# A change to a kernel

A Trainium2 kernel in raw Bass for eight cores. Each change is traced through the code before it is run; then its result is given, and at the end why.

## The inputs

From the reference program:

~~~python
D_MODEL = 1024
BATCH = 4
SEQ = 4096
DEPTH = 1
D_MIX = 2 * D_MODEL
D_POOL = D_MIX // 2
D_MLSTM = D_MIX - D_POOL
POOL_WINDOWS = (2, 4, 8, 16)
N_POOL_GROUPS = len(POOL_WINDOWS)
POOL_GROUP_DIM = D_POOL // N_POOL_GROUPS
N_HEADS = 4
HEAD_DIM = D_MLSTM // N_HEADS
QKV_BLOCK = 4
N_QKV_BLOCKS = D_MLSTM // QKV_BLOCK
CONV_WIDTH = 5
CHUNK = 128
N_DIRS = 2
EPS = 1e-6
NEG_INF = -1e30
def setup_inputs(seed: int = 0) -> dict:
    key = jax.random.key(seed)
    ks = jax.random.split(key, 20)
    nrm = jax.random.normal
    f32 = jnp.float32
    x = nrm(ks[0], (BATCH, SEQ, D_MODEL), f32)
    norm_in_g = 1.0 + 0.1 * nrm(ks[1], (DEPTH, D_MODEL), f32)
    w_in = nrm(ks[2], (DEPTH, D_MODEL, 2 * D_MIX), f32) * D_MODEL ** -0.5
    pool_w = nrm(ks[3], (DEPTH, N_POOL_GROUPS, POOL_GROUP_DIM, POOL_GROUP_DIM), f32) * POOL_GROUP_DIM ** -0.5
    pool_scale = 1.0 + 0.1 * nrm(ks[4], (DEPTH, D_POOL), f32)
    conv_w = nrm(ks[5], (DEPTH, CONV_WIDTH, D_MLSTM), f32) * CONV_WIDTH ** -0.5
    conv_b = 0.01 * nrm(ks[6], (DEPTH, D_MLSTM), f32)
    w_q = nrm(ks[7], (DEPTH, N_QKV_BLOCKS, QKV_BLOCK, QKV_BLOCK), f32) * QKV_BLOCK ** -0.5
    w_k = nrm(ks[8], (DEPTH, N_QKV_BLOCKS, QKV_BLOCK, QKV_BLOCK), f32) * QKV_BLOCK ** -0.5
    w_v = nrm(ks[9], (DEPTH, N_QKV_BLOCKS, QKV_BLOCK, QKV_BLOCK), f32) * QKV_BLOCK ** -0.5
    w_gates = nrm(ks[10], (DEPTH, N_DIRS, 3 * D_MLSTM, 2 * N_HEADS), f32) * (3 * D_MLSTM) ** -0.5
    b_i = 0.1 * nrm(ks[11], (DEPTH, N_DIRS, N_HEADS), f32)
    b_f = jnp.linspace(3.0, 6.0, N_HEADS, dtype=f32) + 0.1 * nrm(ks[12], (DEPTH, N_DIRS, N_HEADS), f32)
    b_gates = jnp.concatenate([b_i, b_f], axis=-1)
    mh_norm_w = 1.0 + 0.1 * nrm(ks[13], (DEPTH, D_MLSTM), f32)
    skip_w = 1.0 + 0.1 * nrm(ks[14], (DEPTH, D_MLSTM), f32)
    w_out = nrm(ks[15], (DEPTH, D_MIX, D_MODEL), f32) * D_MIX ** -0.5
    norm_out_g = 1.0 + 0.1 * nrm(ks[16], (D_MODEL,), f32)
    return {"x": x, "norm_in_g": norm_in_g, "w_in": w_in, "pool_w": pool_w, "pool_scale": pool_scale,
            "conv_w": conv_w, "conv_b": conv_b, "w_q": w_q, "w_k": w_k, "w_v": w_v,
            "w_gates": w_gates, "b_gates": b_gates, "mh_norm_w": mh_norm_w, "skip_w": skip_w,
            "w_out": w_out, "norm_out_g": norm_out_g}
~~~

## The kernel

This version passes the check below. Parts that the changes do not touch are left out, as marked.

~~~python
import numpy as np
import concourse.bass as bass
import concourse.mybir as mybir
from concourse.bass_utils import run_bass_kernel_spmd
F32 = mybir.dt.float32
BF16 = mybir.dt.bfloat16
AF = mybir.ActivationFunctionType
ALU = mybir.AluOpType
D = 1024
SEQ = 4096
NOWN = 2048
EPS = 1e-6
POOL_WINDOWS = (2, 4, 8, 16)
BAND_AT = [0, 130, 262, 398]
BAND_END_AT = [542, 671, 801, 933]
N_BAND = 1072
N_TPE = 9
def merged(*lists):
    placed = []
    for n, elements in enumerate(lists):
        total = sum(w for w, _ in elements) or 1.0
        at = 0.0
        for j, (w, steps) in enumerate(elements):
            placed.append((at / total, n, j, steps))
            at += w
    placed.sort(key=lambda p: p[:3])
    return [s for p in placed for s in p[3]]
def x_list(tiles):
    out = []
    for x in tiles:
        ahead = [("xstat", x + 2)] if x + 2 < 32 and x not in (3, 4) else []
        if x == 5:
            out += [(1.0, [("xstat", 5)]), (1.0, [("xstat", 6)])]
        turn = [("xT", x), ("uTd" if x % 2 else "uTa", x)] if x < N_TPE else [("xtr", x)]
        more = [("xdma", x + 3)] if 5 <= x + 3 < 32 else []
        out.append((1.0, [("xn", x)] + ahead))
        out.append((1.0, turn + more + ([("utst", x // 4)] if x % 4 == 3 and x >= 15 else [])))
    return out
def a_list(b):
    out = [(0.0, [("edge", 0)] if b == 0 else [("halo", b)] + ([("edge", 7)] if b == 7 else []))]
    if b == 0:
        for cc in range(8):
            out.append((2.0, [("mx", 0, cc), ("mxh", cc)]))
            if cc >= 1:
                out.append((1.1, [("conv", 0, cc - 1)]))
        out.append((1.1, [("conv", 0, 7)]))
        return out
    for cc in range(8):
        out.append((1.7, [("mx", b, cc)] + ([("wld", "mz")] if b == 7 and cc == 7 else [])))
    for cc in range(8):
        out.append((1.1, [("conv", b, cc)]))
    if b >= 4:
        out.append((0.0, [("cst", b)]))
        for cc in range(8):
            out.append((0.25, [("q", b, cc)]))
        out.append((0.0, [("qst", b)]))
    return out
def kv_list(T):
    return [(0.5, [("vt", T, 0)]), (0.5, [("vt", T, 1), ("va1", T)] + ([("vrst", T)] if T >= 16 else []))]
def scan_list(d, T, kv=()):
    upd = T != (31 if d == 0 else 16)
    out = [(0.6, [("S", 0, T), ("srst", T), ("ctst", T)])] + list(kv) if d == 0 else []
    def u(h):
        return [("U", d, T, h), ("X", d, T, h)] if upd else []
    def cb(h):
        return [("cb", d, T, h)] if upd else []
    def ev(h):
        return [("hf", T, h)] if d == 0 else [("ho", T, h)]
    out.append((0.8, [("B", d, T, 0)]))
    out.append((1.4, [("dn", d, T, 0)] + u(0)))
    out.append((1.4, ev(0) + ev(1) + cb(0) + u(1)))
    out.append((0.8, cb(1) + [("B", d, T, 1)]))
    out.append((1.4, [("dn", d, T, 1)] + u(2)))
    out.append((1.4, ev(2) + ev(3) + cb(2) + u(3)))
    out.append((0.1, cb(3) + ([("hfst", T)] if d == 0 and T < 30 else [])))
    return out
def b_list(b):
    out = [(2.0, [("ct", T) for T in range(4 * b, 4 * b + 4)] + [("gate", b), ("gb1", b)]), (3.5, [("gexp", b), ("gln", b)])]
    if b < 4:
        out += [(2.0, [("suf", b)]), (0.8, [("gc", b), ("gz", b)]), (1.0, [("gx", b)])]
        for T in range(4 * b, 4 * b + 4):
            out += kv_list(T)
        out.append((0.8, []))
        for h in range(4):
            out.append((1.0, [("UU", b, h), ("X1", b, h)] + ([("cb", 0, 15, h)] if b == 3 else [])))
        return out
    out += [(0.8, [("gc", b), ("gz", b)]), (1.0, [("gx", b)])]
    out += kv_list(4 * b)
    for T in range(4 * b, 4 * b + 4):
        out += scan_list(0, T, kv_list(T + 1) if T % 4 != 3 else ())
        if b == 7 and T < 31:
            out.append((0.0, [("wld", "out", T - 28)]))
    return out
def px_elements(T):
    return [(1.75, [("px", T, 0)]), (1.75, [("px", T, 1)])]
def bulk_list(p):
    first, second = px_elements(2 * p + 1), px_elements(2 * p) if p >= 8 else []
    if p == 15:
        return first + second + [(1.75, [("mz", p, j)]) for j in range(4)]
    out = first + [(1.75, [("pz", p + 1, 0)]), (1.75, [("pz", p + 1, 1)])]
    out += [(0.35, [("band", p + 1, 0)]), (1.75, [("pz", p + 1, 2)]), (0.35, [("band", p + 1, 1)]), (1.75, [("pz", p + 1, 3)])]
    if p == 7:
        return out + [(0.35, [("band", 8, 2)]), (0.35, [("band", 8, 3)])]
    out += [(0.0, ([("wld", "out", 3)] if p == 14 else []) + [("ldu", p - 1)]), (0.35, [("band", p + 1, 2)]), second[0], (0.35, [("band", p + 1, 3)]), second[1]]
    return out + [(1.75, [("mz", p, j)]) for j in range(4)]
def fa_list(T):
    return [(2.5, [("bn", T)]), (2.0, [("rs", T)]), (0.5, [("nm", T)]), (2.5, [("hn", T)]), (0.5, [("sct", T)]),
            (1.5, [("hT", T), ("ymt", T)]), (5.0, [("ym", T)])]
def fb_list(T):
    return [(3.5, [("wo", T, 0), ("oo", T, 0)]), (4.5, [("wo", T, 1), ("oo", T, 1)]), (1.5, [("osq", T)]), (1.0, [("os", T)]),
            (1.0, [("outt", T), ("outst", T)])]
def fold_lists(b):
    if b == 0:
        return [(0.3, [("bdt", i)]) for i in range(32)] + [(0.3, [("fold", cc)]) for cc in range(8)] + [(0.3, [("foldev",)])]
    if b == 1:
        return [(1.5, [("aq", h), ("aqev", h)]) for h in range(2)] + [(0.5, [("ldpw",)])]
    if b == 2:
        return [(1.0, [("pws", g)]) for g in range(4)] + [(1.0, [("pfold", i)]) for i in range(4)]
    if b == 3:
        return [(1.0, [("pfold", i)]) for i in range(4, 16)]
    return []
WEIGHTS_AT = {2: [("wld", "pxT")], 4: [("wld", "pz")]}
def order():
    steps = [("xdma", x) for x in range(5)] + [("cd", 0), ("xstat", 0), ("cd", 1), ("xstat", 1), ("cd", 2)]
    for x in range(5):
        steps += [s for _, e in x_list([x]) for s in e] + {0: [("cd", 3)], 1: [("wld", "mx")], 2: [("cd", 4)]}.get(x, [])
    for b in range(8):
        steps += WEIGHTS_AT.get(b, [])
        steps += merged(a_list(b), b_list(b - 1) if b > 0 else [], x_list([x for x in range(4 * b + 5, 4 * b + 9) if x < 32]),
                        fold_lists(b))
        if b == 7:
            steps += [("ldu", 14)]
    bulk = []
    for p in range(14, 6, -1):
        bulk += bulk_list(p)
    share = sum(w for w, _ in bulk) / 16
    steps += merged(b_list(7), bulk_list(15))
    steps += [("ldx", 30), ("ldx", 29)]
    for T in range(31, 15, -1):
        if T >= 17:
            steps += [("ldc", T - 1), ("ldqv", T - 1)]
        if T == 30:
            steps += [("ldx", 31)]
        if 16 <= T <= 28:
            steps += [("ldx", T)]
        if T == 30:
            steps += [("ldh", 29)]
        if 17 <= T <= 29:
            steps += [("ldh", T - 1)]
        part, w = [], 0.0
        while bulk and (w + bulk[0][0] / 2 <= share * 1.001 or T == 16):
            part.append(bulk.pop(0))
            w += part[-1][0]
        steps += merged(scan_list(1, T) + ([(6.0, [])] if T <= 17 else []), fa_list(T + 1) if T < 31 else [], fb_list(T + 2) if 16 < T < 30 else [], part)
    steps += merged(fa_list(16) + [(3.0, [])], fb_list(18) + fb_list(17)) + [s for _, e in fb_list(16) for s in e]
    return steps
def mm_drain(st):
    kind = st[0]
    return {"xT": ("dve", "uTd") if kind == "xT" and st[1] % 2 else ("act", "uTa"), "mx": ("act", "mx"),
            "conv": ("act", "conv"), "q": ("dve", "q"), "gate": ("dve", "gb1"), "gc": ("act", "gx"), "vt": ("dve", "vt"), "S": ("dve", "SR"), "px": ("act", "px"),
            "pz": ("act", "pz"), "mz": ("act", "mz"), "band": ("dve", "band"), "hT": ("dve", "ymt"), "wo": ("dve", "oo"),
            "aq": ("dve", "aqev"), "pfold": ("act", "pfold")}.get(kind)
class Plan:
    def __init__(self, steps):
        self.steps = steps
        self.nth, self.total = {}, {}
        self.use, self.freed = {}, {"mm": [], "pd": [], "bb": []}
        for st in steps:
            self.total[st[0]] = self.total.get(st[0], 0) + 1
            assert st not in self.nth, st
            self.nth[st] = self.total[st[0]]
            if st[0] == "S":
                self.nth[("SR",) + st[1:]] = self.nth[st]
            kind = st[0]
            if kind == "fold" and st[1] == 0:
                self.take("pd", ("fold",), "dve", ("foldev",))
            elif mm_drain(st):
# ... lines 178 to 181 left out
            elif kind == "U":
                self.take("pd", st, "dve", ("X",) + st[1:])
            elif kind == "B" and st[1] == 0:
                self.take("bb", st, "act", ("hf", st[2], 2 * st[3] + 1))
            elif kind == "B":
                self.take("bb", st, "dve", ("ho", st[2], 2 * st[3] + 1))
    def take(self, ring, st, engine, drain):
        self.use[st] = len(self.freed[ring])
        self.freed[ring].append((engine, drain))
class Lane:
    def __init__(self, name, eng, sems, plan):
        self.name, self.eng, self.sems, self.plan = name, eng, sems, plan
        self.seen = {}
    def wait_ge(self, sem, n):
        if n > self.seen.get(sem, 0):
            self.eng.wait_ge(self.sems[sem], n)
            self.seen[sem] = n
    def after(self, engine, *step):
        self.wait_ge(engine + "_" + step[0], self.plan.nth[step])
class Sems(dict):
    def __init__(self, nc):
        super().__init__()
        self.nc = nc
    def __missing__(self, name):
        self[name] = self.nc.alloc_semaphore(name="s_" + name)
        return self[name]
class K:
    pass
def bank_free(pe, ring, depth, st):
    u = pe.plan.use[st]
    if u >= depth:
        engine, drain = pe.plan.freed[ring][u - depth]
        pe.after(engine, *drain)
def mm(lane, k, *st):
    return k.MM[lane.plan.use[st] % 4]
def build_program():
    nc = bass.Bass("TRN2", target_bir_lowering=False)
    k = K()
    def din(name, shape, dt=F32):
        return nc.dram_tensor(name, shape, dt, kind="ExternalInput").ap()
    k.xl = din("xl", [SEQ, D])
    k.w_in = din("w_in", [D, 4 * D])
    k.w_pxT = din("w_pxT", [D, D])
    k.w_out = din("w_out", [2 * D, D])
    k.pool_w = din("pool_w", [1024, 256])
    k.w4 = din("w4", [128, 32 * 4])
# ... lines 228 to 233 left out
    k.bands = din("bands", [128, N_BAND])
    k.out = nc.dram_tensor("out", [NOWN, D], F32, kind="ExternalOutput").ap()
    def dscr(name, shape, dt):
        return nc.dram_tensor(name, shape, dt, kind="Internal").ap()
# ... lines 238 to 246 left out
    def area(size):
        o = at[0]
        at[0] += (size + 31) // 32 * 32
        return o
    def sb(name, shape, dt, offset):
        return nc.alloc_sbuf_tensor_at("sb_" + name, shape, dt, offset=offset)
    def fresh(name, shape, dt):
        n = 1
        for s in shape[1:]:
            n *= s
        return sb(name, shape, dt, area(n * (4 if dt == F32 else 2)))
    o_wmx = area(16384)
    k.WMX = sb("w_mx", [128, 8, D], BF16, o_wmx)
    k.WMZ = sb("w_mz", [128, 8, D], BF16, o_wmx)
    k.WPX = fresh("w_px", [128, 8, D], BF16)
    k.WPZ = fresh("w_pz", [128, 8, D], BF16)
# ... lines 263 to 265 left out
    k.BND = fresh("bnd", [128, N_BAND], BF16)
# ... lines 267 to 300 left out
    k.PWS = sb("pws", [128, 8, 256], BF16, o_cb + 12288)
    o = area(18944)
    k.G_IN = sb("g_in", [128, D], F32, o)
    k.CD = sb("cd", [128, 40, 128], BF16, o + 4096)
# ... lines 305 to 316 left out
    k.WO = sb("w_out", [128, 16, D], BF16, o)
# ... lines 318 to 331 left out
    k.WPXT = sb("w_pxt", [128, 8, D], BF16, o)
# ... lines 333 to 341 left out
    k.MM = [nc.alloc_psum_tensor(f"ps_mm{i}", [128, 512], F32) for i in range(4)]
    k.BB = nc.alloc_psum_tensor("ps_bb", [128, 2, 512], F32)
    k.PD = nc.alloc_psum_tensor("ps_pd", [128, 2, 512], F32)
# ... lines 345 to 353 left out
    for i in range(3):
        nc.sync.wait_ge(sems[f"outst{i}"], 16 * len([T for T in range(16, 32) if T % 3 == i]))
    return nc
def nth_of(T, ring):
    return len([t for t in range(16, T + 1) if t % ring == T % ring])
def sp_program(sp, k):
    s, e = sp.sems, sp.eng
    for kind, *a in sp.plan.steps:
# ... lines 362 to 384 left out
        elif kind == "utst":
            b = a[0]
            wait_u(sp, 4 * b + 3)
            if b == 3:
                e.dma_start(out=k.UT15_s[:, :, :], in_=k.UT[1][:, :, 384:512]).then_inc(s["utst1"], 16)
            else:
                for i in range(2):
                    e.dma_start(out=k.UT_s[b - 4, :, i, :, :], in_=k.UT[b % 2][:, :, i * 256:(i + 1) * 256]).then_inc(s[f"utst{b % 2}"], 16)
        elif kind == "cst":
            b = a[0]
# ... lines 395 to 402 left out
        elif kind == "ct":
            T = a[0]
# ... lines 405 to 409 left out
            e.dma_start_transpose(out=k.CT[T % 4][:].rearrange("p (c q) -> p c q", q=128),
                                  in_=k.CTB[(T // 4) % 2][:, T % 4, :, :].rearrange("p c q -> p (c q)")).then_inc(s[f"ct{T % 4}"], 16)
        elif kind == "ctst":
            T = a[0]
            sp.wait_ge(f"ct{T % 4}", 16 * (T // 4 + 1))
            e.dma_start(out=k.CT_s[T - 16, :, :], in_=k.CT[T % 4][:]).then_inc(s[f"ctst{T % 4}"], 16)
        elif kind == "srst":
            T = a[0]
            sp.after("dve", "SR", 0, T)
            e.dma_start(out=k.SR_s[T - 16, :, :].rearrange("p (h t) -> p h t", t=128), in_=k.SR[:, :, :]).then_inc(s["srst"], 16)
        elif kind == "vrst":
            T = a[0]
            sp.after("dve", "vt", T, 1)
            sp.after("pool", "va1", T)
            e.dma_start(out=k.VAR_s[T - 16, :, :].rearrange("p (h e) -> p h e", e=257),
                        in_=k.VAR[T % 2][:, :, :]).then_inc(s[f"vrst{T % 2}"], 16)
        elif kind == "hfst":
            T = a[0]
# ... lines 428 to 434 left out
        elif kind == "ldu":
# ... lines 436 to 444 left out
            if p == 7:
                sp.wait_ge("utst1", 16)
                e.dma_start(out=k.UTP[1][:, :, 128:256], in_=k.UT15_s[:, :, :]).then_inc(s["ldu1"], 16)
            else:
                b = p // 2
                sp.wait_ge(f"utst{b % 2}", {4: 32, 5: 48, 6: 64, 7: 80}[b])
                e.dma_start(out=k.UTP[p % 2][:, :, :], in_=k.UT_s[b - 4, :, p % 2, :, :]).then_inc(s[f"ldu{p % 2}"], 16)
        elif kind == "ldc":
            T = a[0]
# ... lines 454 to 462 left out
        elif kind == "ldqv":
            T = a[0]
# ... lines 465 to 472 left out
            if T <= 29:
                sp.after("pe", "U", 1, T + 2, 3)
            sp.wait_ge(f"vrst{T % 2}", 16 * nth_of(T, 2))
            e.dma_start(out=k.VA3[T % 2][:, :, :], in_=k.VAR_s[T - 16, :, :].rearrange("p (h e) -> p h e", e=257)).then_inc(s[f"ldqv{T % 2}"], 16)
            sp.after("pe", "vt", 31, 1)
            sp.after("dve", "xn", 31)
            sp.wait_ge(f"ctst{T % 4}", 16 * (T // 4 - 3))
            e.dma_start(out=k.CT3[T % 2][:], in_=k.CT_s[T - 16, :, :]).then_inc(s[f"ldqv{T % 2}"], 16)
            sp.wait_ge("srst", 16 * (T - 15))
            e.dma_start(out=k.ST[T % 2][:, :, :], in_=k.SR_s[T - 16, :, :].rearrange("p (h t) -> p h t", t=128)).then_inc(s[f"ldqv{T % 2}"], 16)
        elif kind == "ldh":
            T = a[0]
# ... lines 485 to 494 left out
        elif kind == "ldx":
            T = a[0]
# ... lines 497 to 502 left out
            elif T == 29:
                sp.after("pe", "vt", 31, 1)
                sp.after("pe", "gate", 7)
                sp.after("pe", "conv", 7, 7)
            else:
                sp.wait_ge(f"outst{T % 3}", 16 * ldx_nth(T + 3))
            e.dma_start(out=k.OO[T % 3][:], in_=k.xl[T * 128:(T + 1) * 128, :]).then_inc(s[f"ldx{T % 3}"], 16)
        elif kind == "outst":
            T = a[0]
            sp.after("dve", "outt", T)
            e.dma_start(out=k.out[(T - 16) * 128:(T - 15) * 128, :], in_=k.OO[T % 3][:]).then_inc(s[f"outst{T % 3}"], 16)
def ct_free(lane, T):
    if T < 20:
        lane.after("pe", "UU", T // 4 - 1 if T < 16 else 3, 3)
    else:
        lane.after("pe", "U", 0, T - 4, 3)
        lane.wait_ge(f"ctst{T % 4}", 16 * ((T - 4) // 4 - 3))
def c_of(lane, k, T):
    if T == 31:
        lane.after("act", "conv", 7, 7)
        return k.CTB[1][:, 3, :, :]
    lane.wait_ge(f"ldc{T % 3}", 16 * (ldx_nth(T) - (1 if T % 3 == 1 else 0)))
    return k.C3[T % 3]
def qv_of(lane, k, T):
    if T == 31:
        lane.after("dve", "q", 7, 7)
        lane.after("dve", "vt", 31, 1)
        lane.after("pool", "va1", 31)
        lane.after("dve", "SR", 0, 31)
        lane.wait_ge("ct3", 128)
        return k.QTB[1][:, 3, :, :], k.VAR[1], k.CT[3], k.SR
    lane.wait_ge(f"ldqv{T % 2}", 64 * ((31 - T) // 2 + (1 - T % 2)))
    return k.Q3[T % 2], k.VA3[T % 2], k.CT3[T % 2], k.ST[T % 2]
def ldx_nth(T):
    return len([t for t in range(T, 32) if t % 3 == T % 3])
def xt_of(x):
    return x if x in (3, 4) else x % 3
def xt_nth(x):
    return len([t for t in range(x + 1) if xt_of(t) == xt_of(x)])
def wait_turned(lane, x):
    if x < N_TPE:
        lane.after(*(("dve", "uTd", x) if x % 2 else ("act", "uTa", x)))
    else:
        lane.wait_ge(f"tr{x % 2}", 16 * sum(2 if t % 4 == 0 else 1 for t in range(N_TPE + (x - N_TPE) % 2, x + 1, 2)))
def wait_u(lane, x):
    wait_turned(lane, x)
    if x >= 1:
        wait_turned(lane, x - 1)
def pool_program(pool, k):
    s, e = pool.sems, pool.eng
    w_in_v = k.w_in.rearrange("(kc p) c -> p kc c", p=128)
    e.dma_start(out=k.IDB[:], in_=k.ident[:, :], max_dma_last_dim=4096).then_inc(s["c_idb"], 16)
    load_w_mx(pool, k, w_in_v, 0)
    e.memset(k.MH[:], -0.5).then_inc(s["pool_mh"], 1)
    e.memset(k.SUF[:, 3, :], 0.0).then_inc(s["pool_suf3"], 1)
    pool.wait_ge("pool_mh", 1)
    for kind, *a in pool.plan.steps:
        if kind == "xstat":
            x = a[0]
            c = (x % 4) * 4
            pool.after("act", "xstat", x)
            if x >= 4:
                pool.after("dve", "xn", x - 4)
            e.tensor_scalar_add(out=k.SSR[:, c + 1:c + 2], in0=k.SSR[:, c:c + 1], scalar1=EPS).then_inc(s["pool_xms"], 1)
            pool.wait_ge("pool_xms", x + 1)
            e.tensor_tensor(out=k.SSR[:, c + 2:c + 3], in0=k.SSR[:, c + 1:c + 2], in1=k.MH[:, 0:1],
                            op=ALU.pow).then_inc(s["pool_xstat"], 1)
        elif kind == "cd":
            j = a[0]
            pool.wait_ge("c_idb", 16)
# ... lines 573 to 575 left out
        elif kind == "edge":
            if a[0] == 0:
                e.memset(k.MXT[0][:, :, 0:2], 0.0).then_inc(s["pool_edge"], 1)
            else:
                pool.after("pe", "conv", 5, 7)
                pool.after("pe", "gate", 5)
                pool.after("pe", "vt", 23, 1)
                e.memset(k.MXT[1][:, :, 514:516], 0.0).then_inc(s["pool_edge"], 1)
        elif kind == "halo":
            b = a[0]
            pool.after("act", "mx", b - 1, 7)
            if b >= 2:
                pool.after("pe", "conv", b - 2, 7)
                pool.after("pe", "gate", b - 2)
                pool.after("pe", "vt", 4 * (b - 2) + 3, 1)
            e.tensor_copy(out=k.MXT[b % 2][:, :, 0:4], in_=k.MXT[(b - 1) % 2][:, :, 512:516]).then_inc(s["pool_halo"], 1)
        elif kind == "suf":
            b = a[0]
            n = 2 * b
            pool.after("act", "gln", b)
            pool.wait_ge("pool_suf3", 1)
            e.tensor_copy(out=k.SUF[:, 2, :], in_=k.SPL[:, 3, 0:4])
# ... lines 598 to 602 left out
        elif kind == "va1":
            T = a[0]
# ... lines 605 to 611 left out
                pool.after("act", "gx", T // 4)
                vaf_free(pool, T)
                var_free(pool, T)
                e.tensor_copy(out=k.VAF[i][:, :, 256:257], in_=k.GA[:, T - 16, 0:4].unsqueeze(2))
                e.tensor_copy(out=k.VAR[T % 2][:, :, 256:257], in_=k.GA[:, T - 16, 4:8].unsqueeze(2)).then_inc(s["pool_va1"], 1)
        elif kind == "wld":
            if a[0] == "mx":
                pool.wait_ge("xt3", 16)
                load_w_mx(pool, k, w_in_v, 1)
                pool.wait_ge("xt4", 16)
                load_w_mx(pool, k, w_in_v, 2)
                load_w_mx(pool, k, w_in_v, 3)
            elif a[0] == "pxT":
                e.dma_start(out=k.WPXT[:, :, :], in_=k.w_pxT.rearrange("(k p) d -> p k d", p=128),
                            max_dma_last_dim=4096).then_inc(s["c_wpxt"], 16)
            elif a[0] == "pz":
                e.dma_start(out=k.WPZ[:, :, :], in_=w_in_v[:, :, D:2 * D], max_dma_last_dim=4096).then_inc(s["c_wpz"], 16)
                e.dma_start(out=k.BND[:], in_=k.bands[:, :], max_dma_last_dim=4096).then_inc(s["c_bnd"], 16)
            elif a[0] == "mz":
                pool.after("pe", "mx", 7, 7)
                e.dma_start(out=k.WMZ[:, :, :], in_=w_in_v[:, :, 3 * D:4 * D], max_dma_last_dim=4096).then_inc(s["c_wmz"], 16)
            else:
                w_out_v = k.w_out.rearrange("(k p) d -> p k d", p=128)
                part = a[1]
                if part == 0:
                    wait_u(pool, 31)
                    pool.after("dve", "xn", 31)
                elif part == 2:
                    pool.wait_ge("utst0", 64)
                elif part == 3:
                    pool.wait_ge("utst1", 80)
                    pool.after("pe", "pz", 15, 3)
                    pool.after("pe", "mz", 15, 3)
                if part < 3:
                    pool.after("pe", "S", 0, 28 + part)
                k0, k1 = ((12, 16), (9, 12), (0, 4), (4, 9))[part]
                e.dma_start(out=k.WO[:, k0:k1, :], in_=w_out_v[:, k0:k1, :], max_dma_last_dim=4096).then_inc(s["c_wo"], 16)
        elif kind == "rs":
            T = a[0]
            pool.after("dve", "bn", T)
            if T < 31:
                pool.after("act", "hn", T + 1)
            n = 31 - T
            e.tensor_scalar_add(out=k.RS[:, 0:4], in0=k.MV[:, :, 1], scalar1=EPS).then_inc(s["pool_rs1"], 1)
            pool.wait_ge("pool_rs1", n + 1)
            e.tensor_tensor(out=k.RS[:, 4:8], in0=k.RS[:, 0:4], in1=k.MH[:, 0:4], op=ALU.pow).then_inc(s["pool_rs"], 1)
        elif kind == "sct":
            T = a[0]
            c = c_of(pool, k, T)
# ... lines 661 to 664 left out
        elif kind == "ym":
            T = a[0]
# ... lines 667 to 670 left out
            pool.wait_ge("pool_tadd", 32 - T)
            pool.after("act", "mz", p, 3)
            if T <= 29:
                pool.after("pe", "wo", T + 2, 1)
# ... lines 675 to 678 left out
        elif kind == "os":
            T = a[0]
# ... lines 681 to 687 left out
            e.tensor_tensor(out=k.SS[:, 2:3], in0=k.SS[:, 1:2], in1=k.MH[:, 0:1], op=ALU.pow).then_inc(s["pool_os"], 1)
def load_w_mx(pool, k, w_in_v, j):
    pool.eng.dma_start(out=k.WMX[:, :, j * 256:(j + 1) * 256], in_=w_in_v[:, :, 2 * D + j * 256:2 * D + (j + 1) * 256],
                       max_dma_last_dim=4096).then_inc(pool.sems[f"c_wmx{j}"], 16)
def vaf_free(lane, T):
    if 4 <= T < 20:
        lane.after("pe", "UU", T // 4 - 1 if T < 16 else 3, 3)
    elif T >= 20:
        lane.after("pe", "B", 0, T - 4, 1)
        lane.after("pe", "U", 0, T - 4, 3)
def var_free(lane, T):
    if T >= 18:
        lane.wait_ge(f"vrst{T % 2}", 16 * nth_of(T - 2, 2))
    else:
        lane.after("pe", "gc", 3)
        lane.after("pe", "pfold", 15)
def act_program(act, k):
    s, e = act.sems, act.eng
    for kind, *a in act.plan.steps:
        if kind == "xstat":
            x = a[0]
            c = (x % 4) * 4
            act.wait_ge(f"xt{xt_of(x)}", 16 * xt_nth(x))
            if x >= 4:
                act.after("pool", "xstat", x - 4)
            if x >= 1:
                act.after("act", "xstat", x - 1)
            e.activation(out=k.JUNK[:], in_=k.XT[xt_of(x)][:], func=AF.Square, scale=1.0 / 32, accum_out=k.SSR[:, c:c + 1]).then_inc(s["act_xstat"], 1)
        elif kind == "uTa":
# ... lines 717 to 721 left out
            op = e.activation(out=k.UT[b % 2][:, :, i * 128:(i + 1) * 128], in_=src, func=AF.Copy)
            if x >= 4 and i == 0:
                op = e.activation(out=k.UT[(b - 1) % 2][:, :, 512:514], in_=src[:, :, 0:2], func=AF.Copy)
            op.then_inc(s["act_uTa"], 1)
        elif kind == "mxh":
            cc = a[0]
            act.after("pe", "mxh", cc)
            e.activation(out=k.MXT[0][:, cc, 2:4], in_=k.BB[:, cc % 2, 0:2], func=AF.Copy).then_inc(s["act_mxh"], 1)
        elif kind == "mx":
            b, cc = a
            act.after("pe", "mx", b, cc)
            if b >= 2:
                act.after("pe", "conv", b - 2, 7)
                act.after("pe", "gate", b - 2)
                act.after("pe", "vt", 4 * (b - 2) + 3, 1)
                act.after("pool", "halo", b - 1)
            n = 510 if b == 7 else 512
            e.activation(out=k.MXT[b % 2][:, cc, 4:4 + n], in_=mm(act, k, kind, *a)[:, 0:n], func=AF.Copy).then_inc(s["act_mx"], 1)
        elif kind == "conv":
            b, cc = a
            act.after("pe", "conv", b, cc)
            act.wait_ge("c_sm", 16)
            if b >= 2:
# ... lines 745 to 759 left out
        elif kind == "gx":
            b = a[0]
            GP = mm(act, k, "gc", b)
# ... lines 763 to 837 left out
        elif kind == "hn":
            T = a[0]
# ... lines 840 to 848 left out
        elif kind == "osq":
            T = a[0]
# ... lines 851 to 855 left out
def wait_ut_free(lane, x):
    b = x // 4
    if b == 2:
        lane.after("pe", "mxh", 7)
    elif b > 2:
        lane.after("pe", "mx", b - 2, 7)
    if b >= 5:
        lane.wait_ge(f"utst{b % 2}", {5: 16, 6: 32, 7: 48}[b])
def dve_program(dve, k):
    s, e = dve.sems, dve.eng
    for kind, *a in dve.plan.steps:
# ... lines 867 to 920 left out
            e.tensor_tensor(out=k.ZG[:, :, :], in0=mm(dve, k, "gate", b)[:, 0:64].rearrange("p (t g) -> p t g", g=16),
                            in1=k.GBIAS.unsqueeze(1).broadcast_to([128, 4, 16]), op=ALU.add).then_inc(s["dve_gb1"], 1)
        elif kind == "gz":
            b = a[0]
            GP = mm(dve, k, "gc", b)
# ... lines 926 to 1005 left out
        elif kind == "ho":
            T, h = a
            HF = k.HF3[(31 - T) % 3]
# ... lines 1009 to 1015 left out
        elif kind == "bn":
            T = a[0]
            HF = k.HF3[(31 - T) % 3]
# ... lines 1019 to 1028 left out
        elif kind == "nm":
            T = a[0]
# ... lines 1031 to 1033 left out
        elif kind == "ymt":
            T = a[0]
# ... lines 1036 to 1063 left out
        elif kind == "outt":
            T = a[0]
# ... lines 1066 to 1071 left out
def ypt_of(p):
    return (15 - p) % 3
def u_of(lane, k, p):
    if p == 15:
        wait_u(lane, 31)
        return k.UT[1][:, :, 256:512]
    lane.wait_ge(f"ldu{p % 2}", 16 * ((15 - p) // 2 + (1 if p % 2 == 0 else 0)))
    return k.UTP[p % 2]
def pe_program(pe, k):
    s, e = pe.sems, pe.eng
    for st in pe.plan.steps:
        kind, a = st[0], st[1:]
        if st in pe.plan.use and kind not in ("UU", "U", "B"):
# ... lines 1085 to 1145 left out
        elif kind == "gc":
# ... lines 1147 to 1155 left out
            else:
                e.matmul(ps[:, 0:16], lhsT=k.LF, rhs=k.SPL[:, :, 0:4], start=True, stop=True)
                e.matmul(ps[:, 16:32], lhsT=k.LR, rhs=k.SPL[:, :, 4:8], start=True, stop=True)
                e.matmul(ps[:, 32:64], lhsT=k.ONES, rhs=k.SPL[:, :, :], start=True, stop=True).then_inc(s["pe_gc"], 1)
        elif kind == "vt":
            T, half = a
            b, i = T // 4, T % 4
            pe.after("act", "mx", b, 7)
            if b == 0:
                pe.after("act", "mxh", 7)
# ... lines 1166 to 1174 left out
        elif kind == "UU":
            b, h = a
            bank_free(pe, "pd" if h % 2 == 0 else "bb", 1, st)
            pair = k.PD if h % 2 == 0 else k.BB
            pe.after("dve", "vt", 4 * b + 3, 1)
            for i in range(4):
                pe.wait_ge(f"ct{i}", 16 * (b + 1))
            pe.after("pool", "va1", 4 * b + 3)
            for i in range(4):
                for dc in range(2):
# ... lines 1185 to 1187 left out
        elif kind == "S":
            d, T = a
            b, i = T // 4, T % 4
            pe.after("act", "conv", b, 7)
            pe.after("dve", "q", b, 7)
            c, q = k.CTB[b % 2][:, i, :, :], k.QTB[b % 2][:, i, :, :]
# ... lines 1194 to 1198 left out
        elif kind == "B":
            d, T, j = a
            b, i = T // 4, T % 4
            bank_free(pe, "bb", 1, st)
            inter = not (d == 1 and T == 31)
            before = T - 1 if d == 0 else T + 1
            if inter:
                pe.after("act", "cb", d, before, 2 * j + 1)
            if d == 0:
                pe.after("dve", "vt", T, 1)
                pe.after("pool", "va1", T)
                pe.after("dve", "S", d, T)
                va, q, sc = k.VAF[T % 4], k.QTB[b % 2][:, i, :, :], k.ST[T % 2]
            else:
                q, va, _, sc = qv_of(pe, k, T)
            for h in (2 * j, 2 * j + 1):
                op = e.matmul(k.BB[:, h % 2, 0:257], lhsT=sc[:, h, :], rhs=va[:, h, :], start=True, stop=not inter)
                if inter:
                    for dc in range(2):
                        op = e.matmul(k.BB[:, h % 2, 0:257], lhsT=q[:, 2 * h + dc, :], rhs=k.CB[before % 2][h][:, dc, :], start=False, stop=(dc == 1))
            op.then_inc(s["pe_B"], 1)
        elif kind == "U":
            d, T, h = a
            bank_free(pe, "pd", 1, st)
            if d == 0:
                pe.after("dve", "vt", T, 1)
                pe.after("pool", "va1", T)
                pe.wait_ge(f"ct{T % 4}", 16 * (T // 4 + 1))
                ct, va = k.CT[T % 4], k.VAF[T % 4]
            else:
                _, va, ct, _ = qv_of(pe, k, T)
            for dc in range(2):
                op = e.matmul(k.PD[:, dc, 0:257], lhsT=ct[:, h * 256 + dc * 128:h * 256 + (dc + 1) * 128], rhs=va[:, h, :], start=True, stop=True)
            op.then_inc(s["pe_U"], 1)
        elif kind == "fold":
# ... lines 1234 to 1240 left out
                     start=True, stop=True).then_inc(s["pe_fold"], 1)
        elif kind == "aq":
            h = a[0]
            pe.after("dve", "bdt", 31)
            ps = mm(pe, k, *st)
            for c4 in range(4):
                cc = 4 * h + c4
                op = e.matmul(ps[:, c4 * 128:(c4 + 1) * 128], lhsT=k.BDT[:, cc, :], rhs=k.BDT[:, 8 + cc, :], start=True, stop=True)
            op.then_inc(s["pe_aq"], 1)
        elif kind == "pfold":
            i = a[0]
            dt, half = i // 2, i % 2
            pe.wait_ge("c_wpxt", 16)
            pe.after("dve", "pws", 3)
            ps = mm(pe, k, *st)
            for g in (2 * half, 2 * half + 1):
                for k2 in range(2):
                    op = e.matmul(ps[:, (g % 2) * 256:(g % 2 + 1) * 256], lhsT=k.WPXT[:, 2 * g + k2, dt * 128:(dt + 1) * 128],
                                  rhs=k.PWS[:, 2 * g + k2, :], start=(k2 == 0), stop=(k2 == 1))
            op.then_inc(s["pe_pfold"], 1)
        elif kind == "px":
            T, half = a
            u = u_of(pe, k, T // 2)
            pe.after("act", "pfold", 15)
            ps = mm(pe, k, *st)
            for kc in range(8):
                op = e.matmul(ps[:], lhsT=u[:, kc, (T % 2) * 128:(T % 2 + 1) * 128], rhs=k.WPX[:, kc, half * 512:(half + 1) * 512],
                              start=(kc == 0), stop=(kc == 7))
            op.then_inc(s["pe_px"], 1)
        elif kind in ("pz", "mz"):
            p, j = a
            u = u_of(pe, k, p)
            pe.wait_ge("c_w" + kind, 16)
            w = k.WPZ if kind == "pz" else k.WMZ
            ps = mm(pe, k, *st)
            for c2 in range(2):
                cc = 2 * j + c2
                for kc in range(8):
                    op = e.matmul(ps[:, c2 * 256:(c2 + 1) * 256], lhsT=w[:, kc, cc * 128:(cc + 1) * 128], rhs=u[:, kc, :],
                                  start=(kc == 0), stop=(kc == 7))
            op.then_inc(s["pe_" + kind], 1)
        elif kind == "band":
            p, j = a
            pe.wait_ge("c_bnd", 16)
            pe.after("act", "px", 2 * p - 1, 1)
            ps = mm(pe, k, *st)
            hw = POOL_WINDOWS[j] // 2
            at, end = BAND_AT[j], BAND_END_AT[j]
            for c2 in range(2):
                cc = 2 * j + c2
                o = c2 * 256
                def part(t, lo, hi, col):
                    return e.matmul(ps[:, o + lo:o + hi], lhsT=k.PX[t % 5][:, cc * 128:(cc + 1) * 128], rhs=k.BND[:, col:col + hi - lo],
                                    start=(c2 == 0 and t == 2 * p), stop=(c2 == 1 and t == 2 * p - 1), skip_group_check=True)
                part(2 * p, 0, 128 + hw, at + hw)
                if p == 15:
                    part(31, 128 - hw, 256, end)
                else:
                    part(2 * p + 1, 128 - hw, 256, at)
                    part(2 * p + 2, 256 - hw, 256, at)
                op = part(2 * p - 1, 0, hw, at + 128 + hw)
            op.then_inc(s["pe_band"], 1)
        elif kind == "hT":
            T = a[0]
            pe.after("act", "hn", T)
            ps = mm(pe, k, *st).bitcast(BF16)
            for cc in range(8):
                op = e.transpose(ps[:, cc * 128:(cc + 1) * 128], k.HN[:, cc * 128:(cc + 1) * 128], k.IDB[:])
            op.then_inc(s["pe_hT"], 1)
        elif kind == "wo":
            T, half = a
            p, t = T // 2, (T % 2) * 128
            pe.wait_ge("c_wo", 64)
            pe.after("dve", "band", p, 3)
            ps = mm(pe, k, *st)
            for kk in range(16):
                if kk == 8:
                    pe.after("pool", "ym", T)
                lhs = k.YPT[ypt_of(p)][:, kk, t:t + 128] if kk < 8 else k.YM[T % 2][:, kk - 8, :]
                op = e.matmul(ps[:], lhsT=lhs, rhs=k.WO[:, kk, half * 512:(half + 1) * 512], start=(kk == 0), stop=(kk == 15))
            op.then_inc(s["pe_wo"], 1)
def _bands(flip):
    o = np.zeros((128, N_BAND), np.float32)
    for g, w in enumerate(POOL_WINDOWS):
        left = (w - 1) // 2
# ... lines 1326 to 1340 left out
def _pvec(v):
    return np.ascontiguousarray(np.asarray(v, np.float32).reshape(-1, 128).T)
_CACHE = {}
def _prep_inputs(x, norm_in_g, w_in, pool_w, pool_scale, conv_w, conv_b, w_q, w_k, w_v, w_gates, b_gates,
                 mh_norm_w, skip_w, w_out, norm_out_g):
    f = lambda a: np.ascontiguousarray(np.asarray(a, np.float32))
    x = f(x)
    w_in0, w_out0, pool_w0 = f(w_in)[0], f(w_out)[0], f(pool_w)[0].reshape(1024, 256)
    w_pxT = np.ascontiguousarray(w_in0[:, 0:D].T)
    conv_w0, w_g, b_g = f(conv_w)[0], f(w_gates)[0], f(b_gates)[0]
    w4 = np.zeros((128, 32, 4), np.float32)
# ... lines 1352 to 1358 left out
    bcast = np.concatenate([np.tile(v[None, :], (128, 1)) for v in (f(norm_in_g)[0], f(norm_out_g), f(pool_scale)[0])], 1)
    maps = []
    for core in range(8):
# ... lines 1362 to 1370 left out
        small = np.concatenate([_pvec(f(conv_b)[0]), _pvec(f(mh_norm_w)[0]), _pvec(f(skip_w)[0]), _pvec(cw.reshape(-1)),
                                np.tile(bias16[None, :], (128, 1))], 1)
        maps.append({
            "xl": np.ascontiguousarray(xl), "w_in": w_in0, "w_pxT": w_pxT, "w_out": w_out0, "pool_w": pool_w0,
            "w4": np.ascontiguousarray(w4.reshape(128, 128)), "wg": wg_h, "small": np.ascontiguousarray(small), "bmask": bmask,
            "bcast": np.ascontiguousarray(bcast), "cst": cst, "ident": np.eye(128, dtype=np.float32), "bands": _bands(flip),
        })
    return maps
def kernel(**inputs):
    if "nc" not in _CACHE:
        _CACHE["nc"] = build_program()
    nc = _CACHE["nc"]
# ... lines 1383 to 1394 left out
~~~

## The check

Each version is built for the chip and then run in the instruction-level simulator with its race detector on. The run must end, and the outputs must be finite and agree with the reference within bounds. A version can fail by a data race, a semaphore race, a deadlock, NaN or inf, wrong values, a read of memory that it has not written, or a refusal by the build. The simulator fills memory that was never written with NaN and refuses most reads of bytes that still belong to an earlier tile. The race detector takes semaphore waits and drains, with what follows from them, as order. Queue order serves between TensorE's matmuls and transposes, except in the row-tile case below; on another engine it does not order a compute instruction's write after an earlier compute instruction's read, whatever the distance. It also counts as data races, when nothing orders them, two engines on one PSUM bank and 32-partition quadrant, reads included; two matmuls from different row tiles of one tiling mode into one bank and quadrant; and two Pool instructions in which different Q7 cores both read or both write the same 16 partitions, the cores being counted from each operand's start partition. A wait on an engine's compute instruction covers its earlier compute instructions. Most reads of SBUF or PSUM bytes last written under another tensor's name are refused, padding included.

## Change 1, to the kernel above

~~~diff
--- before.py
+++ after.py
@@ -28,14 +28,26 @@
 def x_list(tiles):
     out = []
     for x in tiles:
-        ahead = [("xstat", x + 2)] if x + 2 < 32 and x not in (3, 4) else []
-        if x == 5:
-            out += [(1.0, [("xstat", 5)]), (1.0, [("xstat", 6)])]
         turn = [("xT", x), ("uTd" if x % 2 else "uTa", x)] if x < N_TPE else [("xtr", x)]
-        more = [("xdma", x + 3)] if 5 <= x + 3 < 32 else []
-        out.append((1.0, [("xn", x)] + ahead))
-        out.append((1.0, turn + more + ([("utst", x // 4)] if x % 4 == 3 and x >= 15 else [])))
+        out.append((1.0, ([("xstat", 5)] if x == 5 else []) + [("xn", x)] + ([("xdma", x + 3)] if 5 <= x + 3 < 32 else [])))
+        ahead = [("xstat", x + 1)] if x + 1 < 32 and x != 4 else []
+        out.append((1.0, turn + ahead + ([("utst", x // 4)] if x % 4 == 3 and x >= 15 else [])))
     return out
+def pace(name, i):
+    if name == "px":
+        return ("mx", 1 + i // 4, 1 + 2 * (i % 4))
+    if name == "pz":
+        return ("mx", 3 + i // 4, 1 + 2 * (i % 4))
+    if name == "mz":
+        return ("conv", 7, i)
+    return ("U", 0, 28 + i // 4, i % 4)
+WO_ROWS = (12, 13, 14, 15, 9, 10, 11, 0, 1, 2, 3)
+def paced(steps, names):
+    behind = {}
+    for name, n in names:
+        for i in range(n):
+            behind.setdefault(pace(name, i), []).append(("wld", name, i))
+    return [s for st in steps for s in [st] + behind.get(st, [])]
 def a_list(b):
     out = [(0.0, [("edge", 0)] if b == 0 else [("halo", b)] + ([("edge", 7)] if b == 7 else []))]
     if b == 0:
@@ -46,7 +58,7 @@
         out.append((1.1, [("conv", 0, 7)]))
         return out
     for cc in range(8):
-        out.append((1.7, [("mx", b, cc)] + ([("wld", "mz")] if b == 7 and cc == 7 else [])))
+        out.append((1.7, [("mx", b, cc)]))
     for cc in range(8):
         out.append((1.1, [("conv", b, cc)]))
     if b >= 4:
@@ -56,7 +68,7 @@
         out.append((0.0, [("qst", b)]))
     return out
 def kv_list(T):
-    return [(0.5, [("vt", T, 0)]), (0.5, [("vt", T, 1), ("va1", T)] + ([("vrst", T)] if T >= 16 else []))]
+    return [(0.5, ([("ct", T)] if T < 16 else []) + [("vt", T, 0)]), (0.5, [("vt", T, 1), ("va1", T)] + ([("vrst", T)] if T >= 16 else []))]
 def scan_list(d, T, kv=()):
     upd = T != (31 if d == 0 else 16)
     out = [(0.6, [("S", 0, T), ("srst", T), ("ctst", T)])] + list(kv) if d == 0 else []
@@ -75,7 +87,7 @@
     out.append((0.1, cb(3) + ([("hfst", T)] if d == 0 and T < 30 else [])))
     return out
 def b_list(b):
-    out = [(2.0, [("ct", T) for T in range(4 * b, 4 * b + 4)] + [("gate", b), ("gb1", b)]), (3.5, [("gexp", b), ("gln", b)])]
+    out = [(2.0, ([("ct", T) for T in range(4 * b, 4 * b + 4)] if b >= 4 else []) + [("gate", b), ("gb1", b)]), (3.5, [("gexp", b), ("gln", b)])]
     if b < 4:
         out += [(2.0, [("suf", b)]), (0.8, [("gc", b), ("gz", b)]), (1.0, [("gx", b)])]
         for T in range(4 * b, 4 * b + 4):
@@ -88,8 +100,6 @@
     out += kv_list(4 * b)
     for T in range(4 * b, 4 * b + 4):
         out += scan_list(0, T, kv_list(T + 1) if T % 4 != 3 else ())
-        if b == 7 and T < 31:
-            out.append((0.0, [("wld", "out", T - 28)]))
     return out
 def px_elements(T):
     return [(1.75, [("px", T, 0)]), (1.75, [("px", T, 1)])]
@@ -101,7 +111,7 @@
     out += [(0.35, [("band", p + 1, 0)]), (1.75, [("pz", p + 1, 2)]), (0.35, [("band", p + 1, 1)]), (1.75, [("pz", p + 1, 3)])]
     if p == 7:
         return out + [(0.35, [("band", 8, 2)]), (0.35, [("band", 8, 3)])]
-    out += [(0.0, ([("wld", "out", 3)] if p == 14 else []) + [("ldu", p - 1)]), (0.35, [("band", p + 1, 2)]), second[0], (0.35, [("band", p + 1, 3)]), second[1]]
+    out += [(0.0, [("ldu", p - 1)]), (0.35, [("band", p + 1, 2)]), second[0], (0.35, [("band", p + 1, 3)]), second[1]]
     return out + [(1.75, [("mz", p, j)]) for j in range(4)]
 def fa_list(T):
     return [(2.5, [("bn", T)]), (2.0, [("rs", T)]), (0.5, [("nm", T)]), (2.5, [("hn", T)]), (0.5, [("sct", T)]),
@@ -119,13 +129,11 @@
     if b == 3:
         return [(1.0, [("pfold", i)]) for i in range(4, 16)]
     return []
-WEIGHTS_AT = {2: [("wld", "pxT")], 4: [("wld", "pz")]}
 def order():
-    steps = [("xdma", x) for x in range(5)] + [("cd", 0), ("xstat", 0), ("cd", 1), ("xstat", 1), ("cd", 2)]
+    steps = [("xdma", x) for x in range(5)] + [("cd", 0), ("xstat", 0), ("cd", 1)]
     for x in range(5):
-        steps += [s for _, e in x_list([x]) for s in e] + {0: [("cd", 3)], 1: [("wld", "mx")], 2: [("cd", 4)]}.get(x, [])
+        steps += [s for _, e in x_list([x]) for s in e] + {0: [("cd", 2)], 1: [("cd", 3)], 2: [("wld", "mx"), ("cd", 4)]}.get(x, [])
     for b in range(8):
-        steps += WEIGHTS_AT.get(b, [])
         steps += merged(a_list(b), b_list(b - 1) if b > 0 else [], x_list([x for x in range(4 * b + 5, 4 * b + 9) if x < 32]),
                         fold_lists(b))
         if b == 7:
@@ -135,6 +143,7 @@
         bulk += bulk_list(p)
     share = sum(w for w, _ in bulk) / 16
     steps += merged(b_list(7), bulk_list(15))
+    steps = paced(steps, (("px", 8), ("pz", 8), ("mz", 8), ("out", len(WO_ROWS)))) + [("wld", "wo2")]
     steps += [("ldx", 30), ("ldx", 29)]
     for T in range(31, 15, -1):
         if T >= 17:
@@ -551,6 +560,7 @@
 def pool_program(pool, k):
     s, e = pool.sems, pool.eng
     w_in_v = k.w_in.rearrange("(kc p) c -> p kc c", p=128)
+    w_out_v = k.w_out.rearrange("(k p) d -> p k d", p=128)
     e.dma_start(out=k.IDB[:], in_=k.ident[:, :], max_dma_last_dim=4096).then_inc(s["c_idb"], 16)
     load_w_mx(pool, k, w_in_v, 0)
     e.memset(k.MH[:], -0.5).then_inc(s["pool_mh"], 1)
@@ -621,31 +631,30 @@
                 pool.wait_ge("xt4", 16)
                 load_w_mx(pool, k, w_in_v, 2)
                 load_w_mx(pool, k, w_in_v, 3)
-            elif a[0] == "pxT":
-                e.dma_start(out=k.WPXT[:, :, :], in_=k.w_pxT.rearrange("(k p) d -> p k d", p=128),
-                            max_dma_last_dim=4096).then_inc(s["c_wpxt"], 16)
-            elif a[0] == "pz":
-                e.dma_start(out=k.WPZ[:, :, :], in_=w_in_v[:, :, D:2 * D], max_dma_last_dim=4096).then_inc(s["c_wpz"], 16)
-                e.dma_start(out=k.BND[:], in_=k.bands[:, :], max_dma_last_dim=4096).then_inc(s["c_bnd"], 16)
-            elif a[0] == "mz":
-                pool.after("pe", "mx", 7, 7)
-                e.dma_start(out=k.WMZ[:, :, :], in_=w_in_v[:, :, 3 * D:4 * D], max_dma_last_dim=4096).then_inc(s["c_wmz"], 16)
-            else:
-                w_out_v = k.w_out.rearrange("(k p) d -> p k d", p=128)
-                part = a[1]
-                if part == 0:
+            elif a[0] == "wo2":
+                pool.wait_ge("utst1", 80)
+                pool.after("pe", "pz", 15, 3)
+                pool.after("pe", "mz", 15, 3)
+                e.dma_start(out=k.WO[:, 4:9, :], in_=w_out_v[:, 4:9, :], max_dma_last_dim=4096).then_inc(s["c_wo"], 16)
+            else:
+                name, i = a
+                pool.after("pe", *pace(name, i))
+                if name == "px":
+                    e.dma_start(out=k.WPXT[:, i, :], in_=k.w_pxT[i * 128:(i + 1) * 128, :], max_dma_last_dim=4096).then_inc(s["c_wpxt"], 16)
+                elif name == "pz":
+                    if i == 0:
+                        e.dma_start(out=k.BND[:], in_=k.bands[:, :], max_dma_last_dim=4096).then_inc(s["c_bnd"], 16)
+                    e.dma_start(out=k.WPZ[:, i, :], in_=w_in_v[:, i, D:2 * D], max_dma_last_dim=4096).then_inc(s["c_wpz"], 16)
+                elif name == "mz":
+                    pool.after("pe", "mx", 7, 7)
+                    e.dma_start(out=k.WMZ[:, i, :], in_=w_in_v[:, i, 3 * D:4 * D], max_dma_last_dim=4096).then_inc(s["c_wmz"], 16)
+                else:
+                    row = WO_ROWS[i]
                     wait_u(pool, 31)
                     pool.after("dve", "xn", 31)
-                elif part == 2:
-                    pool.wait_ge("utst0", 64)
-                elif part == 3:
-                    pool.wait_ge("utst1", 80)
-                    pool.after("pe", "pz", 15, 3)
-                    pool.after("pe", "mz", 15, 3)
-                if part < 3:
-                    pool.after("pe", "S", 0, 28 + part)
-                k0, k1 = ((12, 16), (9, 12), (0, 4), (4, 9))[part]
-                e.dma_start(out=k.WO[:, k0:k1, :], in_=w_out_v[:, k0:k1, :], max_dma_last_dim=4096).then_inc(s["c_wo"], 16)
+                    if row < 4:
+                        pool.wait_ge("utst0", 64)
+                    e.dma_start(out=k.WO[:, row, :], in_=w_out_v[:, row, :], max_dma_last_dim=4096).then_inc(s["c_wo"], 16)
         elif kind == "rs":
             T = a[0]
             pool.after("dve", "bn", T)
@@ -1250,7 +1259,7 @@
         elif kind == "pfold":
             i = a[0]
             dt, half = i // 2, i % 2
-            pe.wait_ge("c_wpxt", 16)
+            pe.wait_ge("c_wpxt", 128)
             pe.after("dve", "pws", 3)
             ps = mm(pe, k, *st)
             for g in (2 * half, 2 * half + 1):
@@ -1270,7 +1279,7 @@
         elif kind in ("pz", "mz"):
             p, j = a
             u = u_of(pe, k, p)
-            pe.wait_ge("c_w" + kind, 16)
+            pe.wait_ge("c_w" + kind, 128)
             w = k.WPZ if kind == "pz" else k.WMZ
             ps = mm(pe, k, *st)
             for c2 in range(2):
@@ -1310,7 +1319,7 @@
         elif kind == "wo":
             T, half = a
             p, t = T // 2, (T % 2) * 128
-            pe.wait_ge("c_wo", 64)
+            pe.wait_ge("c_wo", 16 * (len(WO_ROWS) + 1))
             pe.after("dve", "band", p, 3)
             ps = mm(pe, k, *st)
             for kk in range(16):
~~~

### Trace

1. The diff, in its order.
   - `x_list`: `xstat` moves from two tiles ahead to one, and `xdma x+3` moves from after the turn to after `xn x`. Touches XT and SSR.
   - `pace`, `WO_ROWS`, `paced` are new. Each row load that `paced` names becomes a step behind a PE step.
   - `a_list`: `wld mz` goes. `kv_list`/`b_list`: the `ct` step for T < 16 moves beside `vt`; the `wld out` steps go.
   - `bulk_list(14)`: `wld out 3` goes. `WEIGHTS_AT` goes.
   - `order`: one `xstat` in the prologue, `cd` and `wld mx` shifted, `paced(...)` applied, then `wo2`.
   - Pool: row loads into WPXT, WPZ, WMZ, WO on `c_wpxt`, `c_wpz`, `c_wmz`, `c_wo`; BND on `c_bnd`.
   - PE: waits become 128, 128, and `16 * (len(WO_ROWS) + 1)`.

2. `xstat` order. The prologue gives 0; x = 0..3 append 1, 2, 3, 4; x = 4 appends none; x = 5 puts 5 before `xn 5` and 6 after its turn; later x append x+1 and x = 31 none. So the order is 0..31, once each, which `pool.wait_ge("pool_xms", x + 1)` needs. Act's `xstat x+1` waits for XT filled by `xdma x+1`, listed after `xn x-2`: for x = 5, `xdma 6` stands at x = 3. Earlier in the list, so no cycle here.

3. `xdma x+3` after `xn x`. Tile 8 lands in slot 2, last read by `xn 5`, and the step now stands directly behind `xn 5`. The SP lines for `xdma` are left out, so its own waits cannot be read; the list order leaves the slot's last listed reader before it.

4. Semaphore counts. `c_wpxt`, `c_wpz` and `c_wmz` each get 8 increments of 16, total 128, and the waits ask for 128. `c_wo` gets 11 rows plus `wo2`, that is 12 × 16 = 192, and 16 × (11 + 1) = 192. Several DMAs share one semaphore, and the Trainium skill's page on DMA warns that a partial count over DMAs in flight says nothing about which bytes landed. Every wait here asks for the full total, which only complete landings reach. No semaphore race. Rows 12..15, 9..11, 0..3 and 4..8 cover all 16 rows of WO.

5. `wo2` stands before the T loop and waits for `pz 15 3`, whose step comes from `bulk_list(14)`. Does Pool sit before something PE needs first? The bulk total is 7 × 22.4 + 11.9 = 168.7, the share 10.54. Elements up to `pz 15 3` weigh 1.75 × 4 + 0.35 + 1.75 + 0.35 = 9.45 before it, and 9.45 + 0.875 = 10.325 fits, so `pz 15 3` is in T = 31. At T = 31 there is no `fa_list` or `fb_list`, and `scan_list(1, 31)` names no printed Pool step. PE's `qv_of` at 31 needs `va1 31`, which Pool has behind it. The wait can be met although it points forward in the list.

6. This raises the general test: does each paced load land before its PE consumer in PE's own order? PE runs `for st in pe.plan.steps` in order, so a consumer's wait blocks every later PE step.
   - `mz`: loads follow `conv 7 i`, in block 7; the first `mz 15` is in the following `merged(b_list(7), bulk_list(15))`. Good.
   - `pz`: loads follow `mx 3` and `mx 4`; the first `pz 15` is at T = 31. Good.
   - `out`: loads follow `U 0 28..30`, i = 10 giving `U 0 30 2`; `upd` is true for T = 30, so the step exists. The first `wo` comes at T = 29. Good.
   - `px`: loads follow `mx (1 + i // 4, 1 + 2 * (i % 4))`, that is `mx 1 1, 1 3, 1 5, 1 7, 2 1, 2 3, 2 5, 2 7`. The consumer `pfold` begins in `fold_lists(2)`, in the very block of the last four. Which is first, `pfold 0` or `mx 2 7`?

7. Run `merged` for b = 2. It places an element at (weight before it) / (list total).
   - `a_list(2)`: halo weighs 0, eight `mx` at 1.7 give 13.6, eight `conv` at 1.1 give 8.8; b < 4 adds nothing. Total 22.4. `mx 2 5` is at 8.5 / 22.4 = 0.379, `mx 2 6` at 10.2 / 22.4 = 0.455, `mx 2 7` at 11.9 / 22.4 = 0.531.
   - `fold_lists(2)`: four `pws` at 1.0, four `pfold` at 1.0, total 8. `pfold 0` is at 4 / 8 = 0.5.
   So `pfold 0` sorts at 0.5, ahead of `mx 2 7` at 0.531. `paced` only inserts steps behind existing ones, so it does not alter that.

8. Follow the two engines. PE reaches `pfold 0` and does `pe.wait_ge("c_wpxt", 128)`. Pool's loads i = 0..6 can go out, as `mx 2 5` is before `pfold 0`, giving 7 × 16 = 112. Load i = 7 does `pool.after("pe", *pace(name, i))`, which is the wait for `pe_mx` at the count of `mx 2 7`. That matmul group is behind `pfold 0` in PE's queue. Nothing else printed increments `c_wpxt`. Could the eighth come another way? The old single `pxT` load is deleted, and the px row line is the only one left. PE waits for Pool and Pool for PE, on every schedule.

9. Remaining places. `ct` for T < 16 now stands beside `vt`; `UU` still waits for all four `ct` semaphores at 16(b+1), and the `UU` elements come after all `kv_list(T)` in `b_list`, so each transpose is listed first. The SP wait lines of `ct` are partly left out. WPXT's region and whatever shared it before are in left-out lines; the loads now start in block 1 rather than at its end, and whether an earlier user of those bytes is ordered ahead cannot be read from the printed code. `k.WPXT[:, i, :]` takes `w_pxT[i * 128:(i + 1) * 128, :]`, matching the former `(k p) d -> p k d` view, and casting fp32 to BF16 from the Pool queue is where the Trainium skill's page on DMA places casts.

10. Weighing. The counts, `wo2`, the x order and the other three weights close. One fault is certain: `pfold 0` at 0.5 precedes `mx 2 7` at 0.531, and the eighth row of WPXT waits for the latter while the former needs all eight. A race over WPXT's earlier bytes is only possible and rests on unseen lines. The forecast is a stop in block 2, with `c_wpxt` at 112 of 128.

Verdict before the run: it deadlocks (chance of passing: 3 in 100).

### Result

The version deadlocked.

~~~text
DeadlockException: Deadlock detected!
simulate(): machine quiescent with 5 timeline(s) still parked — deadlock:
  Core 0: PE waits for PL, PL waits for PE.
  Core 0: PE is stuck at I-5634 (EventSemaphore, just before kernel.py:1267): s_c_wpxt (Sem186) is 112 and must be >= 128. PL I-932 (DMACopy, kernel.py:643) would add 16, but comes 1 instruction after I-931, where PL is stuck.
  Core 0: PL is stuck at I-931 (EventSemaphore, just before kernel.py:643): s_pe_mx (Sem123) is 23 and must be >= 24. PE I-5653 (Matmult, kernel.py:1119) would add 1, but comes 19 instructions after I-5634, where PE is stuck; 40 more instructions would add to it.
  Core 0: ACT is stuck at I-1691 (EventSemaphore, just before kernel.py:846): s_pe_pfold (Sem194) is 0 and must be >= 1. PE I-5639 (Matmult, kernel.py:1267) would add 1, but comes 5 instructions after I-5634, where PE is stuck; 15 more instructions would add to it.
  Core 0: SP is stuck at I-240 (EventSemaphore, just before kernel.py:376): s_dve_xn (Sem110) is 16 and must be >= 17. DVE I-3023 (TensorScalarPtr, kernel.py:886) would add 1, but comes 20 instructions after I-3003, where DVE is stuck; 15 more instructions would add to it.
  Core 0: DVE is stuck at I-3003 (EventSemaphore, just before kernel.py:955): s_pe_vt (Sem148) is 8 and must be >= 9. PE I-5644 (Matmult, kernel.py:1181) would add 1, but comes 10 instructions after I-5634, where PE is stuck; 55 more instructions would add to it.
~~~

## Trying a fix

Steps 7 and 8 found this fault. PE at I-5634 has s_c_wpxt at 112 of 128; Pool at I-931 has s_pe_mx at 23 of 24, and the 24th is "mx 2 7". The repair must put all eight paces ahead of "pfold 0", hence at "mx 2 6" or sooner.

~~~diff
--- before.py
+++ after.py
@@ -36,5 +36,5 @@
 def pace(name, i):
     if name == "px":
-        return ("mx", 1 + i // 4, 1 + 2 * (i % 4))
+        return ("mx", 2, max(i - 1, 0))
     if name == "pz":
         return ("mx", 3 + i // 4, 1 + 2 * (i % 4))
~~~

Rows 0 and 1 follow "mx 2 0" and row 7 follows "mx 2 6", at 0.455 against 0.5 for "pfold 0", so 128 can be reached. Eight increments remain. Every row now stands behind block 1's Pool steps, as the old single load did, which keeps its order towards earlier users of those bytes. The remaining risk is a second fault in the moved x, ct or WO steps, whose waits are partly left out; that seems less likely than a pass. Chance of passing: 77 in 100.

The patched version passed the check.

The pass confirms that `pfold 0` can be reached in step order; it was not run on a chip. The patch cures the cycle but gives up the four loads paced through block 1, and issues rows 0 and 1 together behind `mx 2 0`. The try's "hence at "mx 2 6" or sooner" holds only while `pfold 0` stays put; moving `pfold` later would do too. Its order towards earlier users of `WPXT` rests on left-out lines. No other printed pace shows the slip.

## Why change 1 failed

The deciding rule comes from the code and the message: PE issues in step order and blocks at a wait, so a count that it waits for may not depend on a later PE step. Before the change, one `wld pxT` at the head of block 2 filled `WPXT`, and that load had no wait of its own on a PE step. A chip would hang too, since the same semaphore waits form the cycle; the Trainium skill's page on debugging hangs names unsatisfiable semaphore waits as a cause.

The trace in hindsight. Steps 7 and 8 decided it, and their forecast of the count matches the message.

Step 5 stands: `scan_list(1, 31)` holds only `B`, `dn`, `U`, `X`, `ho` and `cb`, none of them a printed Pool step, and the patched version runs past that forward wait.

Steps 3 and 9 rested on left-out SP lines and on the unseen `WPXT` region. The patched version passes with the moved `xdma` steps. It starts the `WPXT` loads in block 2, so its pass does not settle whether a start in block 1 would be free of a race with an earlier user.

To carry over. When one weight load is split into pieces paced behind an engine's own steps, compute where the last piece's trigger and the first consumer fall in that engine's merged order; a consumer that waits for the full count must come after the last trigger.
